# A change to a kernel

A Trainium2 kernel in Tile. Each change is traced through the code before it is run; then its result is given, and at the end why.

## The inputs

From the reference program:

~~~python
D_MODEL = 2048
BATCH = 1
SEQ = 256
DEPTH = 1
S5_WIDTH = D_MODEL // 2
S5_GROUP = 16
S5_GROUPS = S5_WIDTH // S5_GROUP
S5_STATE = 64
S5_DT_MIN = 0.001
S5_DT_MAX = 0.1
DN_HEADS = 8
DN_DK = 128
DN_DV = 128
DN_QK_WIDTH = DN_HEADS * DN_DK
DN_V_WIDTH = DN_HEADS * DN_DV
DN_CONV = 4
DN_CHUNK = 64
DN_DT_MIN = 0.001
DN_DT_MAX = 0.1
FFN_DIM = 5632
FFN_CONV = 3
NORM_EPS = 1e-6
OFF_U = S5_WIDTH
OFF_QKV = OFF_U + 2 * DN_QK_WIDTH + DN_V_WIDTH
OFF_Z = OFF_QKV + DN_V_WIDTH
OFF_BETA = OFF_Z + DN_HEADS
OFF_ALPHA = OFF_BETA + DN_HEADS
OFF_GS = OFF_ALPHA + D_MODEL
N_IN = OFF_GS + D_MODEL
SPLITS = [OFF_U, OFF_QKV, OFF_Z, OFF_BETA, OFF_ALPHA, OFF_GS]
kernel_name = "hybrid_s5_gdn_convffn"
~~~

The reference program's inputs, by name, type and shape:

~~~text
x: float32 [1, 256, 2048]
mix_norm_w: float32 [1, 2048]
w_in: float32 [1, 2048, 9232]
s5_log_dt: float32 [1, 64]
s5_a_re: float32 [1, 64, 64]
s5_a_im: float32 [1, 64, 64]
s5_b_re: float32 [1, 64, 64, 16]
s5_b_im: float32 [1, 64, 64, 16]
s5_c_re: float32 [1, 64, 16, 64]
s5_c_im: float32 [1, 64, 16, 64]
s5_d: float32 [1, 1024]
s5_glu_w: float32 [1, 1024, 4096]
dn_conv_w: float32 [1, 4, 3072]
dn_a_log: float32 [1, 8]
dn_dt_bias: float32 [1, 8]
dn_norm_w: float32 [1, 128]
dn_proj_w: float32 [1, 1024, 2048]
w_out: float32 [1, 2048, 2048]
ffn_norm_w: float32 [1, 2048]
ffn_up: float32 [1, 2048, 11264]
ffn_conv_w: float32 [1, 3, 11264]
ffn_down: float32 [1, 5632, 2048]
final_norm_w: float32 [2048]
~~~

## The kernel

This version passes the check below. Parts that the changes do not touch are left out, as marked.

~~~python
import math
from contextlib import ExitStack
import numpy as np
import concourse.bass as bass
import concourse.tile as tile
from concourse import mybir
from concourse._compat import with_exitstack
F32 = mybir.dt.float32
F32R = mybir.dt.float32r
AF = mybir.ActivationFunctionType
ALU = mybir.AluOpType
AX = mybir.AxisListType
PSUM = bass.MemoryType.PSUM
T = 256
D = 2048
KD = D // 128
S5W = 1024
NCT = S5W // 128
NQ = 32
M2 = T // 2
H = 8
DK = 128
FF = 5632
NFF = FF // 128
EPS = 1e-6
MAGIC = 1.5 * 2.0 ** 23
TWO_PI = 2.0 * math.pi
# ... lines 28 to 30 left out
PI_IN = 3.1415925
TURN = 6.2831850
RATES = (1.5, 0.7, 1.0, 3.0)
EVAC = 2500
WARM = 8
NORM = (2.3, 2.0)
STEPS = (2, 4, 5, 3)
_C = {}
def _consts():
    cols = []
    off = 0
    def add(name, a):
        nonlocal off
        _C[name] = (off, off + a.shape[1])
        off += a.shape[1]
        cols.append(a.astype(np.float32))
    p = np.arange(128)
    r = p % 64
    par = p // 64
    c = np.arange(64)
    same = par[:, None] == par[None, :]
    add("ident", np.eye(128))
    add("e4", (p % 32 == 0)[:, None])
    add("sel", (p[:, None] % 16 == np.arange(16)[None, :]) & (p[:, None] < 32))
    first = off
    add("pw", np.stack([np.full(128, 0.5)] * 4 + [np.full(128, -0.5)] * 4, 1))
    add("i2", (r[:, None] == c[None, :]))
    add("neg", np.where(c[None, :] >= r[:, None], 0.0, -1e30))
    add("m1", ((r[:, None] % 2 == 0) & (c[None, :] == r[:, None] + 1)))
# ... lines 60 to 67 left out
    add("same", same)
    return first, second, np.ascontiguousarray(np.concatenate(cols, 1))
NCONST_A, NCONST_B, _CONST = _consts()
_W = (128, 9, 264, 96)
COLS = [(sum(_W[:i]), sum(_W[:i + 1])) for i in range(4)]
NCOL_A, NCOL_B, NCOL = (COLS[i][1] for i in (1, 2, 3))
def f32(ap):
    return ap.bitcast(F32)
@with_exitstack
def hybrid_trunk(ctx: ExitStack, tc: tile.TileContext, x, x_t, cols, s5_bc, w_in, s5_glu_w, dn_a_log, dn_dt_bias,
                 dn_proj_w, w_out, ffn_up, ffn_down, final_norm_w, consts, out):
    nc = tc.nc
    V, A, G, PE, SP = nc.vector, nc.scalar, nc.gpsimd, nc.tensor, nc.sync
    x, out = x[0], out[0]
    w_in, glu_w, dn_proj_w, w_out = w_in[0], s5_glu_w[0], dn_proj_w[0], w_out[0]
    ffn_up, ffn_down = ffn_up[0], ffn_down[0]
    base = ctx.enter_context(tc.tile_pool(name="base", bufs=1))
    wp = ctx.enter_context(tc.tile_pool(name="wp", bufs=2))
    ev = ctx.enter_context(tc.tile_pool(name="ev", bufs=2))
    pmm = ctx.enter_context(tc.tile_pool(name="pmm", bufs=4, space=PSUM))
    paux = ctx.enter_context(tc.tile_pool(name="paux", bufs=4, space=PSUM))
    def place(pool, n):
        G.memset(pool.tile([128, n], F32, name="place")[:, :1], 0.0)
    def aux():
        return paux.tile([128, 512], F32, tag="aux", name="aux")
    recent = {}
    extra = []
    turn = [0]
    ahead = []
    def load(w, kc, kk, c0, ncol):
        wr = wp.tile([128, kk, ncol], F32, tag="wr", name="wr", bufs=3)
        with tc.high_priority(offset=3000):
            SP.dma_start(wr, w[kc * 128:(kc + kk) * 128, c0:c0 + ncol].rearrange("(k p) c -> p k c", p=128))
        return wr
    def load_split(w, kc, kk, c0, ncol):
        wr = ahead.pop(0) if ahead else load(w, kc, kk, c0, ncol)
        parts = []
        hk = kk // 2
        for i in range(2):
            turn[0] += 1
            pool = extra[0] if extra and turn[0] % 6 >= 4 else wp
            nb = 2 if pool is not wp else 4
            wh = pool.tile([128, hk, ncol], F32R, tag="wh", name="wh", bufs=nb)
            wl = pool.tile([128, hk, ncol], F32R, tag="wl", name="wl", bufs=nb)
            with tc.high_priority(offset=2000):
                A.copy(wh, wr[:, i * hk:(i + 1) * hk])
                recent["split"] = V.tensor_tensor(wl, wr[:, i * hk:(i + 1) * hk], f32(wh), op=ALU.subtract)
            parts.append((wh, wl))
        return [(h[:, k], l[:, k]) for h, l in parts for k in range(hk)]
    def bank():
        return pmm.tile([128, 512], F32, tag="mm", name="mm")
    def stream(w, kt, c0, ncol, acts, on_tile, first_ct=None, halves=True, bank=bank):
        nt = ncol // 128
        ct0 = c0 // 128 if first_ct is None else first_ct
        kk = min(kt, 1024 // ncol)
        ps = [bank() for _ in range(nt)]
        for kc in range(0, kt, kk):
            for k, (wh, wl) in enumerate(load_split(w, kc, kk, c0, ncol)):
                kg = kc + k
                first, last = kg == 0, kg == kt - 1
                for j in range(nt):
                    cs = slice(j * 128, (j + 1) * 128)
                    if halves:
                        PE.matmul(ps[j], wh[:, cs], acts[:, kg, :], start=first, stop=False)
                    else:
                        PE.matmul(ps[j][:, :T], wh[:, cs], acts[:, kg, :T], start=first, stop=False)
                        PE.matmul(ps[j][:, :T], wh[:, cs], acts[:, kg, T:], start=False, stop=False)
                    recent["mm"] = PE.matmul(ps[j][:, :T], wl[:, cs], acts[:, kg, :T], start=False, stop=last)
            yield
        for j in range(nt):
            on_tile(ct0 + j, ps[j])
    def stream_tok(w, kt, c0, acts, on_block, col0=None, tail=0):
        ps = [bank() for _ in range(2)]
        def mms(kc, wt, h, out=None, cols=slice(0, 512), first=False):
            out = ps[h] if out is None else out
            for k, (wh, wl) in enumerate(wt):
                kg = kc + k
                hi = acts[:, kg, 128 * h:128 * (h + 1)]
                lo = acts[:, kg, T + 128 * h:T + 128 * (h + 1)]
                PE.matmul(out, hi, wh[:, cols], start=(kg == 0 or (first and k == 0)), stop=False)
                PE.matmul(out, hi, wl[:, cols], start=False, stop=False)
                PE.matmul(out, lo, wh[:, cols], start=False, stop=(kg == kt - 1))
        c = c0 if col0 is None else col0
        late = []
        for kc in range(0, kt, 2):
# ... lines 153 to 162 left out
        if not tail:
            on_block(c, 1, ps[1])
            return
        rest = bank()[:, :256]
        for kc, wt in late[-2:]:
            mms(kc, wt, 1, ps[1][:, :256], slice(0, 256))
        for kc, wt in late[-2:]:
            mms(kc, wt, 1, rest, slice(256, 512), kc == late[-2][0])
        on_block(c, 1, ps[1][:, :256])
        on_block(c + 256, 1, ps[1][:, 256:], rest)
    def evac(ps, dst):
        tmp = ev.tile([128, T], F32, tag="evt", name="evt")
        A.copy(tmp, ps[:, T:])
        V.tensor_tensor(dst, ps[:, :T], tmp, op=ALU.add)
    def split(src, hi, lo):
        A.copy(hi, src)
        V.tensor_tensor(lo, src, f32(hi), op=ALU.subtract)
    def chain(*gens):
        for g in gens:
            yield from g
    def blocks(w, kt, c0, c1, acts, on_tile, first_ct=None, halves=True):
        for c in range(c0, c1, 256):
            yield from stream(w, kt, c, 256, acts, on_tile,
                              None if first_ct is None else first_ct + (c - c0) // 128, halves)
    def blocks_tok(w, kt, c0, c1, acts, on_block):
        for c in range(c0, c1, 512):
            yield from stream_tok(w, kt, c, acts, on_block, c - c0)
    later = []
    def defer(steps, f):
        later.append([steps, f])
    def drive(main, aux_gen=None, rate=1.0):
        acc = 0.0
        for _ in main:
            due = [e for e in later if e[0] <= 1]
            later[:] = [[n - 1, f] for n, f in later if n > 1]
            for _, f in due:
                f()
            if aux_gen is not None:
                acc += rate
                while acc >= 1.0:
                    acc -= 1.0
                    next(aux_gen, None)
    def drain(gen):
        for _ in gen:
            pass
    pcol = base.tile([128, NCOL_A], F32, name="pcol")
    cmix, cd = (pcol[:, a:b] for a, b in COLS[:2])
    cst = base.tile([128, NCONST_A], F32, name="cst")
    half_pi = base.tile([128, 1], F32, name="half_pi")
    mh = base.tile([128, 2], F32, name="mh")
    rs = base.tile([128, 2], F32, name="rs")
    rb = base.tile([128, T], F32, name="rb")
    hbuf = base.tile([128, KD, 2 * T], F32R, tag="h", name="h1")
    p1stack = ExitStack()
    p1 = p1stack.enter_context(tc.tile_pool(name="p1", bufs=1))
    xt = p1.tile([128, KD, T], F32, tag="g16a", name="xt")
    xv = x_t.rearrange("(k p) t -> p k t", p=128)
    def C(name):
        a, b = _C[name]
        return cst[:, a:b]
    ident = C("ident")
    V.memset(half_pi, math.pi / 2)
    V.memset(mh, -0.5)
    p2stack = ExitStack()
    p2 = p2stack.enter_context(tc.tile_pool(name="p2", bufs=1))
    kq = p2.tile([128, 2, 4, 4, 2, 64], F32, name="kq")
    vv = p2.tile([128, 4, 4, 2, 64], F32, name="vv")
    zt = p2.tile([128, 4, 4, 2, 64], F32, name="zt")
    ustack = ExitStack()
    u = ustack.enter_context(tc.tile_pool(name="up", bufs=1)).tile([128, NCT, 2, M2], F32, name="u")
    s5stack = ExitStack()
    s5 = s5stack.enter_context(tc.tile_pool(name="s5", bufs=1))
    prm = s5.tile([128, NCOL - NCOL_B], F32, name="prm")
    lr, li, ldt = prm[:, :32], prm[:, 32:64], prm[:, 64:96]
    with tc.high_priority(offset=10000):
        last = None
        def then(dst, src):
            nonlocal last
            if last is None:
                last = SP.dma_start(dst, src)
            else:
                with tc.issue_after(last.ins):
                    last = SP.dma_start(dst, src)
        def then_w(k, n=2):
            nonlocal last
            if n == 2:
                ahead.append(wp.tile([128, 2, 512], F32, tag="wr", name="wr", bufs=3))
            then(ahead[-1][:, k % 2:k % 2 + n], w_in[k * 128:(k + n) * 128, :512].rearrange("(k p) c -> p k c", p=128))
        ahead.append(wp.tile([128, 2, 512], F32, tag="wr", name="wr", bufs=3))
        then_w(0, 1)
        then(xt[:, 0:2], xv[:, 0:2])
        then(pcol, cols[:, :NCOL_A])
        then_w(1, 1)
        then(prm, cols[:, NCOL_B:])
        then(xt[:, 2:4], xv[:, 2:4])
        then_w(2)
# ... lines 259 to 263 left out
        then_w(8)
        then(cst, consts[:, :NCONST_A])
        then(xt[:, 12:16], xv[:, 12:16])
    scr0 = s5.tile([128, 4096], F32, tag="scr", name="scr0")
    pos = [0]
    def sl(n, *dims):
        a = scr0[:, pos[0]:pos[0] + n]
        pos[0] += n
        return a
    eb, dt, lrdt, mag, th = (sl(32) for _ in range(5))
    ones = zt.rearrange("p n h g s -> p (n h g s)")[:, :128]
    dg0 = zt.rearrange("p n h g s -> p (n h g s)")[:, 128:384]
# ... lines 276 to 279 left out
    G.tensor_tensor(dt, eb, ldt, op=ALU.pow)
    def split_x(k):
        w = cmix[:, 96 + k:97 + k]
        A.activation(hbuf[:, k, :T], xt[:, k], AF.Copy, scale=w)
        V.scalar_tensor_tensor(hbuf[:, k, T:], xt[:, k], w, f32(hbuf[:, k, :T]), op0=ALU.mult, op1=ALU.subtract)
    def warm_up():
        ps = aux()
        for _ in range(WARM):
            PE.matmul(ps[:, :128], ones, ones, start=True, stop=True)
    warm_up()
    def norm_x():
        ps = aux()
        for k in range(KD):
            split_x(k)
            if k % 2:
                A.activation(sqx[:, T * (k - 1):T * (k + 1)], xt[:, k - 1:k + 1].rearrange("p k t -> p (k t)"), AF.Square)
            if k == KD - 1:
                with tc.issue_after(recent["mm"].ins):
                    for i in range(KD):
                        r = slice(32 * (i % 4), 32 * (i % 4) + 32)
                        PE.matmul(ps[r, :T], ones[:, :32], sqx[:, T * i:T * (i + 1)], start=(i < 4), stop=(i >= KD - 4),
                                  skip_group_check=True, tile_position=(0, 32 * (i % 4)))
            if k == 5:
                V.tensor_tensor(lrdt, lr, dt, op=ALU.mult)
# ... lines 304 to 308 left out
        for _ in range(2):
            yield
        ps = aux()
        for h in range(2):
            PE.matmul(ps[:, h:h + 1], tot[:, 128 * h:128 * (h + 1)], C("e4"), start=True, stop=True)
        with tc.high_priority(offset=1000):
            V.tensor_scalar(rs, ps[:, :2], 1.0 / D, EPS, op0=ALU.mult, op1=ALU.add)
            recent["rs"] = G.tensor_tensor(rs, rs, mh, op=ALU.pow)
        for _ in range(3):
            yield
        with tc.high_priority(offset=1000):
            for h in range(2):
                A.activation(dg0[:, 128 * h:128 * (h + 1)], ident, AF.Copy, scale=rs[:, h:h + 1])
        ps = aux()
        PE.matmul(ps[:, :T], ones, dg0, start=True, stop=True)
        recent["rb"] = A.copy(rb, ps[:, :T])
        while not waiting:
            yield
        for ct, ps in waiting:
            on_u(ct, ps)
        yield
    bx = s5.tile([128, NCT, 2, 2, 128], F32, name="bx")
    ct_ = s5.tile([128, 4, NCT, 128], F32, name="ct")
    ht = s5.tile([128, NCT, 128], F32, name="ht")
    lo_t = s5.tile([128, NQ, 16], F32, name="lo_t")
    hi_t = s5.tile([128, NQ, 8], F32, name="hi_t")
    col = s5.tile([128, 5, NQ], F32, name="col")
    us = s5.tile([128, NCT, 2, M2], F32, name="us")
    def s5_prep():
        bn = s5.tile([128, 2, NQ, 16], F32, tag="X", name="bn")
        SP.dma_start(bn.rearrange("p i q h -> p i (q h)"), s5_bc[:, :2])
        n0, hl, ll = sl(32), sl(32), sl(32)
        V.tensor_scalar(n0, th, 1.0 / TWO_PI, MAGIC, op0=ALU.mult, op1=ALU.add)
        V.tensor_scalar(n0, n0, MAGIC, None, op0=ALU.subtract)
        V.scalar_tensor_tensor(hl, n0, -C1, th, op0=ALU.mult, op1=ALU.add)
        V.scalar_tensor_tensor(hl, n0, -C2, hl, op0=ALU.mult, op1=ALU.add)
        V.tensor_scalar(ll, n0, -C3, None, op0=ALU.mult)
        yield
        hk, nk, lk, ang = (sl(256).rearrange("p (j q) -> p j q", j=8) for _ in range(4))
        for j in range(8):
            V.tensor_scalar(hk[:, j], hl, float(2 ** j), None, op0=ALU.mult)
            V.tensor_scalar(lk[:, j], ll, float(2 ** j), None, op0=ALU.mult)
        yield
        V.tensor_scalar(nk, hk, 1.0 / TWO_PI, MAGIC, op0=ALU.mult, op1=ALU.add)
        V.tensor_scalar(nk, nk, MAGIC, None, op0=ALU.subtract)
        V.scalar_tensor_tensor(hk, nk, -C1, hk, op0=ALU.mult, op1=ALU.add)
        V.scalar_tensor_tensor(hk, nk, -C2, hk, op0=ALU.mult, op1=ALU.add)
        yield
        V.scalar_tensor_tensor(lk, nk, -C3, lk, op0=ALU.mult, op1=ALU.add)
        V.tensor_tensor(ang, hk, lk, op=ALU.add)
        V.tensor_scalar(ang, ang, PI_IN, -PI_IN, op0=ALU.min, op1=ALU.max)
        yield
        ab, sn, cs, sh = (sl(32) for _ in range(4))
        V.scalar_tensor_tensor(ab, ang[:, 0], -1.0, ang[:, 0], op0=ALU.mult, op1=ALU.max)
        with tc.issue_after(recent["rb"].ins):
            A.activation(sn, ang[:, 0], AF.Sin)
        A.activation(cs, ab, AF.Sin, bias=half_pi, scale=-1.0)
        A.activation(sh, ang[:, 0], AF.Sin, scale=0.5)
        tn = nk
        V.tensor_scalar(tn, ang, 1.0 / TWO_PI, None, op0=ALU.mult)
        for tab, j0, nb in ((lo_t, 1, 4), (hi_t, 5, 3)):
            V.memset(tab[:, :, 0:1], 0.0)
            for k in range(nb):
                n = 2 ** k
                V.tensor_tensor(tab[:, :, n:2 * n], tab[:, :, :n], tn[:, j0 + k, :, None].to_broadcast([128, NQ, n]), op=ALU.add)
            wrap = sl(NQ * 2 ** nb).rearrange("p (q n) -> p q n", q=NQ)
            V.tensor_scalar(wrap, tab, MAGIC, None, op0=ALU.add)
            V.tensor_scalar(wrap, wrap, MAGIC, None, op0=ALU.subtract)
            V.tensor_tensor(tab, tab, wrap, op=ALU.subtract)
            yield
        ar, ai, m2, cr, ci = (col[:, i, :] for i in range(5))
        yield
        with tc.issue_after(recent["split"].ins):
            V.tensor_tensor(ar, mag, cs, op=ALU.mult)
            V.tensor_tensor(ai, mag, sn, op=ALU.mult)
            V.tensor_tensor(m2, mag, mag, op=ALU.mult)
            nr, t0, den = sl(32), sl(32), sl(32)
            V.tensor_tensor(t0, sh, sh, op=ALU.mult)
            V.scalar_tensor_tensor(t0, t0, 2.0, mag, op0=ALU.mult, op1=ALU.mult)
            V.scalar_tensor_tensor(nr, mag, -1.0, t0, op0=ALU.add, op1=ALU.subtract)
        V.tensor_tensor(den, lr, lr, op=ALU.mult)
        V.tensor_tensor(t0, li, li, op=ALU.mult)
        V.tensor_tensor(den, den, t0, op=ALU.add)
        V.reciprocal(den, den)
        yield
        V.tensor_tensor(cr, nr, lr, op=ALU.mult)
        V.tensor_tensor(t0, ai, li, op=ALU.mult)
        V.tensor_tensor(cr, cr, t0, op=ALU.add)
        V.tensor_tensor(cr, cr, den, op=ALU.mult)
        V.tensor_tensor(ci, ai, lr, op=ALU.mult)
        V.tensor_tensor(t0, nr, li, op=ALU.mult)
        V.tensor_tensor(ci, ci, t0, op=ALU.subtract)
        V.tensor_tensor(ci, ci, den, op=ALU.mult)
        yield
        t1 = s5.tile([128, NQ, 16], F32, tag="tmp", name="t1", bufs=2)
        t2 = s5.tile([128, NQ, 16], F32, tag="tmp", name="t2", bufs=2)
        def cmul(o, i, f_re, f_im):
            fr = f_re[:, :, None].to_broadcast([128, NQ, 16])
            fi = f_im[:, :, None].to_broadcast([128, NQ, 16])
            V.tensor_tensor(t1, i[0], fr, op=ALU.mult)
            V.tensor_tensor(t2, i[1], fi, op=ALU.mult)
            V.tensor_tensor(o[0], t1, t2, op=ALU.subtract)
            yield
            V.tensor_tensor(t1, i[0], fi, op=ALU.mult)
            V.tensor_tensor(t2, i[1], fr, op=ALU.mult)
            V.tensor_tensor(o[1], t1, t2, op=ALU.add)
            yield
        bni = [bn[:, i] for i in range(2)]
        bbi = [sl(512).rearrange("p (q h) -> p q h", q=NQ) for _ in range(2)]
        yield from cmul(bbi, bni, cr, ci)
        yield from cmul(bni, bbi, ar, ai)
        bm = p1.tile([128, 2, NQ, 2, 2, 16], F32, tag="g16a", name="bm")
        with tc.issue_after(recent["rs"].ins):
            G.memset(bm, 0.0)
        for i in range(2):
            for e, src in enumerate((bni[i], bbi[i])):
                for r in range(2):
                    A.copy(bm[64 * r:64 * r + 64, i, :, e, r, :], src[64 * r:64 * r + 64])
        for _ in range(STEPS[0]):
            yield
        for c in range(NCT):
            ps = aux()
            for s in range(2):
                for i in range(2):
                    o = 256 * s + 128 * i
                    PE.transpose(ps[:, o:o + 128], bm[:, i, 4 * c + 2 * s:4 * c + 2 * s + 2].rearrange("p q e r h -> p (q e r h)"), ident)
            A.copy(bx[:, c].rearrange("p s i n -> p (s i n)"), ps)
            if c % 2:
                yield
        cn = s5.tile([128, 2, NQ, 16], F32, tag="tab", name="cn")
        SP.dma_start(cn.rearrange("p i q h -> p i (q h)"), s5_bc[:, 2:])
        G.memset(ct_[:, :2], 0.0)
        for i in range(2):
            for r in range(2):
                A.activation(ct_[64 * r:64 * r + 64, i].rearrange("p c (q r h) -> p (c q) r h", q=4, r=2)[:, :, r], cn[64 * r:64 * r + 64, i],
                             AF.Copy, scale=1.0 - 2.0 * i)
        yield
        cv = [ct_[:, i].rearrange("p c (q s) -> p (c q) s", q=4) for i in range(4)]
        for q0 in range(0, NQ, 16):
            q = slice(q0, q0 + 16)
            t1 = s5.tile([128, 16, 32], F32, tag="tmp", name="t1", bufs=2)
            t2 = s5.tile([128, 16, 32], F32, tag="tmp", name="t2", bufs=2)
            fr = ar[:, q, None].to_broadcast([128, 16, 32])
            fi = ai[:, q, None].to_broadcast([128, 16, 32])
            V.tensor_tensor(t1, cv[0][:, q], fr, op=ALU.mult)
            V.tensor_tensor(t2, cv[1][:, q], fi, op=ALU.mult)
            V.tensor_tensor(cv[2][:, q], t1, t2, op=ALU.add)
            yield
            V.tensor_tensor(t1, cv[1][:, q], fr, op=ALU.mult)
            V.tensor_tensor(t2, cv[0][:, q], fi, op=ALU.mult)
            V.tensor_tensor(cv[3][:, q], t1, t2, op=ALU.subtract)
            yield
        G.memset(ht, 0.0)
        ps = aux()
        for c in range(NCT):
            for pr in range(4):
                q = 4 * c + pr
                for i in range(2):
                    PE.matmul(ps[32 * pr:32 * pr + 32, 32 * c:32 * c + 32],
                              bm[:, i, q, 1].rearrange("p r h -> p (r h)"), cv[i][:, q],
                              start=(i == 0), stop=(i == 1), tile_position=(0, 32 * pr))
        for pr in range(4):
            A.copy(ht[32 * pr:32 * pr + 32, :, 32 * pr:32 * pr + 32],
                   ps[32 * pr:32 * pr + 32, :256].rearrange("p (c s) -> p c s", c=NCT))
        yield
    def s5_tile(c):
        scr = s5.tile([128, 4, 1024], F32, tag="scr", name="scr")
        av, bv, zv, wv = (scr[:, i, :].rearrange("p (q i m) -> p q i m", q=4, i=2) for i in range(4))
        tab = s5.tile([128, 2, 4, M2], F32, tag="tab", name="tab")
        tn = s5.tile([128, 4, 8, 16], F32, tag="tmp", name="tn", bufs=2)
        rn = s5.tile([128, 4, 8, 16], F32, tag="tmp", name="rn", bufs=2)
        q4 = slice(4 * c, 4 * c + 4)
        V.tensor_tensor(tn, hi_t[:, q4, :, None].to_broadcast([128, 4, 8, 16]),
                        lo_t[:, q4, None, :].to_broadcast([128, 4, 8, 16]), op=ALU.add)
        V.tensor_scalar(rn, tn, MAGIC, None, op0=ALU.add)
        V.scalar_tensor_tensor(tn, rn, MAGIC, tn, op0=ALU.subtract, op1=ALU.subtract)
        A.activation(rn, tn, AF.Abs)
        A.activation(tab[:, 0].rearrange("p q m -> p (q m)"), rn.rearrange("p q a b -> p (q a b)"), AF.Sin,
                     bias=half_pi, scale=-TURN)
        A.activation(tab[:, 1].rearrange("p q m -> p (q m)"), tn.rearrange("p q a b -> p (q a b)"), AF.Sin, scale=-TURN)
        yield
        pss = [aux() for _ in range(2)]
        for s in range(2):
            for i in range(2):
                for b in range(2):
                    rows = slice(64 * b, 64 * b + 64)
                    PE.matmul(pss[b][:, 256 * s + 128 * i:256 * s + 128 * i + 128], bx[rows, c, s, i, :], us[rows, c, s, :],
                              start=True, stop=True)
        for b in range(2):
            pv = pss[b].rearrange("p (s i m) -> p s i m", s=2, i=2)
            V.tensor_tensor(av[:, b::2], pv, tab[:, 0, b::2, None, :].to_broadcast([128, 2, 2, M2]), op=ALU.mult)
            V.tensor_tensor(bv[:, b::2], pv, tab[:, 1, b::2, None, :].to_broadcast([128, 2, 2, M2]), op=ALU.mult)
            yield
        V.tensor_tensor(zv[:, :, 0], av[:, :, 0], bv[:, :, 1], op=ALU.add)
        V.tensor_tensor(zv[:, :, 1], av[:, :, 1], bv[:, :, 0], op=ALU.subtract)
        yield
        for pr in range(4):
            m2 = col[:, 2, 4 * c + pr:4 * c + pr + 1].to_broadcast([128, M2])
            for i in range(2):
                V.tensor_tensor_scan(wv[:, pr, i], m2, zv[:, pr, i], 0.0, ALU.mult, ALU.add)
            if pr % 2:
                yield
        X = s5.tile([128, 2, 4, M2 + 1], F32, tag="X", name="X")
        G.memset(X[:, :, :, 0:1], 0.0)
        V.tensor_tensor(av, wv, tab[:, 0, :, None, :].to_broadcast([128, 4, 2, M2]), op=ALU.mult)
        yield
        V.tensor_tensor(bv, wv, tab[:, 1, :, None, :].to_broadcast([128, 4, 2, M2]), op=ALU.mult)
        yield
        V.tensor_tensor(X[:, 0, :, 1:], av[:, :, 0], bv[:, :, 1], op=ALU.subtract)
        V.tensor_tensor(X[:, 1, :, 1:], bv[:, :, 0], av[:, :, 1], op=ALU.add)
        yield
        ps = aux()
        for e in range(2):
            for i in range(3 - e):
                for pr in range(4):
                    r = slice(32 * pr, 32 * pr + 32)
                    if i < 2:
                        lhs, rhs = ct_[:, (2 if e == 0 else 0) + i, c, r], X[:, i, pr, e:e + M2]
                    else:
                        lhs, rhs = ht[:, c, r], u[:, c, 0, :]
                    PE.matmul(ps[r, M2 * e:M2 * (e + 1)], lhs, rhs, start=(i == 0), stop=(i == 2 - e),
                              skip_group_check=True, tile_position=(0, 32 * pr))
        uc = u[:, c].rearrange("p e m -> p (e m)")
        V.scalar_tensor_tensor(uc, uc, cd[:, c:c + 1], ps[:, :T], op0=ALU.mult, op1=ALU.add)
        yield
    def s5_all():
        yield from s5_prep()
        for c in range(NCT):
            yield from s5_tile(c)
    def on_u(ct, ps):
        with tc.high_priority(offset=EVAC):
            V.tensor_tensor(u[:, ct].rearrange("p e m -> p m e"), ps[:, :T].rearrange("p (m e) -> p m e", e=2),
                            rb.rearrange("p (m e) -> p m e", e=2), op=ALU.mult)
        if ct % 4 == 3:
            cs = slice(ct - 3, ct + 1)
            for s in range(2):
                for b in range(2):
                    for e in range(2):
                        pr = 2 * s + b
                        G.dma_start(us[64 * b + 32 * e:64 * b + 32 * e + 32, cs, s, :], u[32 * pr:32 * pr + 32, cs, e, :])
    waiting = []
    def on_u_late(ct, ps):
        waiting.append((ct, ps))
    def chunked(t, hd):
        return t[:, :, hd % 4, hd // 4, :]
    def by_chunk(ap):
        return ap.rearrange("p (n s) -> p n s", n=4)
    def on_qkv(ct, ps):
        c = ct - 8
        pad = ev.tile([128, 3 + T], F32, tag="pad", name="pad")
        G.memset(pad[:, :3], 0.0)
        with tc.high_priority(offset=EVAC):
            V.tensor_tensor(pad[:, 3:], ps[:, :T], rb, op=ALU.mult)
        acc = ev.tile([128, T], F32, tag="cacc", name="cacc")
        A.activation(acc, pad[:, 3:], AF.Copy, scale=cmix[:, 72 + c:73 + c])
        for k in (2, 1, 0):
            V.scalar_tensor_tensor(acc, pad[:, k:k + T], cmix[:, 24 * k + c:24 * k + c + 1], acc, op0=ALU.mult, op1=ALU.add)
        A.activation(chunked(kq[:, 1 - c // 8] if c < 16 else vv, c % 8), by_chunk(acc), AF.Silu)
    def on_z(ct, ps):
        tmp = ev.tile([128, T], F32, tag="evt", name="evt")
        with tc.high_priority(offset=EVAC):
            V.tensor_tensor(tmp, ps[:, :T], rb, op=ALU.mult)
        A.activation(chunked(zt, ct - 32), by_chunk(tmp), AF.Silu)
    nx = norm_x()
    for _ in range(4):
        next(nx)
    s5g = chain(nx, s5_all())
    drive(stream(w_in, KD, 0, 512, hbuf, on_u_late, halves=False), nx, NORM[0])
    drive(stream(w_in, KD, 512, 256, hbuf, on_u, halves=False, bank=aux), s5g, NORM[1])
    drive(stream(w_in, KD, 768, 256, hbuf, on_u, halves=False), s5g, RATES[0])
    drive(blocks(w_in, KD, 1024, 4096, hbuf, on_qkv, halves=False), s5g, RATES[1])
    drive(blocks(w_in, KD, 4096, 5120, hbuf, on_z, halves=False), s5g, RATES[2])
    g1 = p1.tile([128, 2, D], F32, tag="g16a", name="g1")
    def gate(dst):
        def f(c0, h, ps):
            recent["sig"] = A.activation(dst[:, h, c0:c0 + 512], ps, AF.Sigmoid, scale=rs[:, h:h + 1])
        return f
    drive(blocks_tok(w_in, KD, 5136, 7184, hbuf, gate(g1)), s5g, RATES[2])
    drain(s5g)
    s5stack.close()
    rstack = ExitStack()
    rp_ = rstack.enter_context(tc.tile_pool(name="rp", bufs=1, side="right"))
    ys5 = rp_.tile([128, NCT, 2 * T], F32R, name="ys5")
    ydn = rp_.tile([128, H, 2 * T], F32R, name="ydn")
    g2 = rp_.tile([128, 2, D], F32, name="g2")
    place(rp_, 24)
    with tc.issue_after(recent["sig"].ins):
        for c in range(NCT):
            y = ev.tile([128, T], F32, tag="cacc", name="yg")
# ... lines 598 to 600 left out
    dn = p2stack.enter_context(tc.tile_pool(name="dn", bufs=1))
    gt = dn.tile([128, 16], F32, name="gt")
    bt = dn.tile([128, 16], F32, name="bt")
    eg = dn.tile([128, 4, 16], F32, name="eg")
    neg_eg = dn.tile([128, 16], F32, name="neg_eg")
    dtab = dn.tile([128, 16, 64], F32, name="dtab")
    st = dn.tile([128, 2, 4, 128], F32, name="st")
    cst2 = dn.tile([128, NCONST_B - NCONST_A], F32, name="cst2")
    sums = dn.tile([128, 4, 128], F32, tag="vn", name="sums")
    same = ev.tile([128, 128], F32, tag="pad", name="same")
    vec = dn.tile([128, 2, H], F32, name="vec")
    SP.dma_start(cst2, consts[:, NCONST_A:NCONST_B])
    SP.dma_start(sums.rearrange("p i n -> p (i n)"), consts[:, NCONST_B:NCONST_B + 512])
    SP.dma_start(same, consts[:, NCONST_B + 512:])
    SP.dma_start(vec[:, 0], dn_a_log[0:1].to_broadcast([128, H]))
    SP.dma_start(vec[:, 1], dn_dt_bias[0:1].to_broadcast([128, H]))
    def K(name):
        a, b = _C[name]
        return cst2[:, a - NCONST_A:b - NCONST_A]
    def stream_ba():
        ps = bank()
        wr = wp.tile([128, KD, 16], F32, tag="wr", name="wr", bufs=3)
        SP.dma_start(wr, w_in[:, 5120:5136].rearrange("(k p) c -> p k c", p=128))
        for kc in range(0, KD, 4):
            wb = wp.tile([128, 4, 128], F32R, tag="wh", name="wb", bufs=4)
            G.memset(f32(wb[:, :, 32:]), 0.0)
            split(wr[:, kc:kc + 4], wb[:, :, :16], wb[:, :, 16:32])
            for k in range(4):
                PE.matmul(ps, wb[:, k, :], hbuf[:, kc + k, :], start=(kc + k == 0), stop=(kc + k == KD - 1))
            yield
        recent["ba"] = ps
    def decays(ps):
        bap = ev.tile([128, T], F32, tag="cacc", name="bap")
        A.copy(bap[:32], ps[:32, T:])
        V.tensor_tensor(bap[:32], ps[:32, :T], bap[:32], op=ALU.add)
        V.tensor_tensor(bap[:32], bap[:32], rb[:32], op=ALU.mult)
        for _ in range(STEPS[1]):
            yield
        na = dn.tile([128, 1, H], F32, name="na")
        A.activation(na[:, 0], vec[:, 0], AF.Exp)
        pt = aux()
        for n in range(4):
            for g in range(2):
                PE.matmul(pt[64 * g:64 * g + 64, 16 * n:16 * (n + 1)], bap[:32, 64 * n:64 * n + 64], C("sel")[:32], start=True, stop=True)
        pv = pt[:, :64].rearrange("p (n s e) -> p n s e", n=4, s=2)
        w = dn.tile([128, 16, 4, H], F32, tag="o", name="w")
        xa, m, ab, e, s, s2, p, t, b = (w[:, i] for i in range(9))
        A.activation(b, pv[:, :, 0, :], AF.Exp, scale=-1.0)
        V.tensor_scalar(b, b, 1.0, None, op0=ALU.add)
        V.tensor_tensor(xa, pv[:, :, 1, :], vec[:, 1:2].to_broadcast([128, 4, H]), op=ALU.add)
        V.tensor_scalar(m, xa, 0.0, None, op0=ALU.max)
        V.scalar_tensor_tensor(ab, xa, -1.0, xa, op0=ALU.mult, op1=ALU.max)
        A.activation(e, ab, AF.Exp, scale=-1.0)
        V.tensor_scalar(t, e, 2.0, None, op0=ALU.add)
        V.reciprocal(t, t)
        V.tensor_tensor(s, e, t, op=ALU.mult)
        V.tensor_tensor(s2, s, s, op=ALU.mult)
# ... lines 658 to 660 left out
        V.scalar_tensor_tensor(p, p, 1.0, s, op0=ALU.add, op1=ALU.mult)
        V.scalar_tensor_tensor(m, p, 2.0, m, op0=ALU.mult, op1=ALU.add)
        g4, b4 = (a.rearrange("p (n h) -> p n h", n=4) for a in (gt, bt))
        for g in range(2):
            r, hs = slice(64 * g, 64 * g + 64), slice(4 * g, 4 * g + 4)
            V.reciprocal(b4[r], b[r, :, hs])
            V.scalar_tensor_tensor(g4[r], m[r, :, hs], -1.0, na[r, :, hs].to_broadcast([64, 4, 4]), op0=ALU.mult, op1=ALU.mult)
        for _ in range(STEPS[2]):
            yield
        pc = aux()
        for i in range(4):
            PE.matmul(pc[:, 16 * i:16 * (i + 1)], sums[:, i, :], gt, start=True, stop=True)
        gc = dn.tile([128, 16], F32, name="gc")
        A.activation(eg.rearrange("p i n -> p (i n)"), pc[:, :64], AF.Exp)
        V.tensor_copy(gc, pc[:, :16])
        V.tensor_scalar(neg_eg, eg[:, 0], -1.0, None, op0=ALU.mult)
        for q in range(2):
            gb = gc[:, 8 * q:8 * q + 8, None].to_broadcast([128, 8, 64])
            dg = dn.tile([128, 8, 64], F32, tag="vs", name="dg", bufs=2)
            V.tensor_tensor(dg, K("i2")[:, None, :].to_broadcast([128, 8, 64]), gb, op=ALU.mult)
            yield
            pd = aux()
            PE.matmul(pd, same, dg.rearrange("p h c -> p (h c)"), start=True, stop=True)
            t = dn.tile([128, 8, 64], F32, tag="o", name="t")
            V.tensor_tensor(t, pd.rearrange("p (h c) -> p h c", h=8), gb, op=ALU.subtract)
            V.tensor_tensor(t, t, K("neg")[:, None, :].to_broadcast([128, 8, 64]), op=ALU.add)
            A.activation(dtab[:, 8 * q:8 * q + 8], t, AF.Exp)
    def h4(ap):
        return ap.rearrange("p (h c) -> p h c", h=4)
    def bc4(ap, n):
        return ap[:, :, None].to_broadcast([ap.shape[0], 4, n])
    def cat(ap):
        return ap.rearrange("p h c -> p (h c)")
    held = {}
    rows = [slice(64 * g, 64 * g + 64) for g in range(2)]
    tbs = [dn.tile([128, 4, 128], F32, name=f"tb{i}") for i in range(2)]
    xbs = [dn.tile([128, 4, 128], F32, name=f"xb{i}") for i in range(3)]
    for t in tbs + xbs:
        G.memset(t, 0.0)
    def dn_pre(n):
        i4 = slice(4 * n, 4 * n + 4)
        sm = dn.tile([128, 6, 8], F32, tag="sm", name="sm", bufs=4)
        ssq, rp, brk, f_ = (sm[:, i] for i in range(4))
        ke = dn.tile([128, 4, 128], F32, tag="ke", name="ke", bufs=3)
        for i in range(2):
            ps = aux()
            for h in range(4):
                PE.transpose(ps[:, 128 * h:128 * (h + 1)], kq[:, i, n, h].rearrange("p g s -> p (g s)"), ident)
            sq = ev.tile([128, 128], F32, tag="pad", name="sq")
            for h in range(4):
# ... lines 711 to 714 left out
        V.tensor_scalar(ssq, ssq, EPS, None, op0=ALU.add)
# ... lines 716 to 718 left out
        yield
        ps = aux()
        for h in range(4):
            for g in range(2):
                PE.matmul(ps[64 * g:64 * g + 64, 128 * h:128 * (h + 1)], kq[:, 0, n, h, g], kq[:, :, n, h, g],
                          start=True, stop=True)
        par = n % 2
        tb, xb = tbs[par], xbs[n % 3]
        at = dn.tile([128, 4, 64], F32, tag="at", name="at", bufs=3)
        tm = dn.tile([128, 4, 64], F32, tag=f"nm{par}", name="tm")
# ... lines 729 to 735 left out
        def cb(name):
            return K(name)[:, None, :].to_broadcast([128, 4, 64])
        def transpose_nm():
            xm = ev.tile([128, 4, 64], F32, tag="cacc", name="xm")
            V.transpose(cat(xm), cat(nm))
            for g in range(2):
                A.copy(xb[rows[g], :, 64 * g:64 * g + 64], xm[rows[g]])
        def even(t, b):
            return t.rearrange("p h (j t b) -> p h j t b", t=2, b=b)[:, :, :, 0]
        def mm(lhs, rhs):
            ps = aux()
            for h in range(4):
                PE.matmul(ps[32 * h:32 * h + 32, :128], lhs[:, h], rhs[:, h], start=True, stop=True, tile_position=(0, 32 * h))
            return ps[:, :128]
        def turned(t):
            ps = aux()
            PE.transpose(ps[:, :128], t, ident)
            return ps[:, :128]
        def evens(b):
            ne = dn.tile([128, 4, 32], F32, tag=f"pm{par}", name="ne")
            A.copy(ne.rearrange("p h (j b) -> p h j b", b=b), even(nm, b))
            return ne
        xm = ev.tile([128, 4, 64], F32, tag="cacc", name="xm")
        V.tensor_tensor(xm, tm, cb("m1"), op=ALU.mult)
        V.tensor_tensor(xm, cb("i2"), xm, op=ALU.subtract)
        nm = dn.tile([128, 4, 64], F32, tag=f"nm{par}", name="nm")
# ... lines 762 to 765 left out
        for b in (2, 4, 8, 16, 32):
# ... lines 767 to 770 left out
            pt = ev.tile([128, 128], F32, tag="evt", name="pt")
# ... lines 772 to 774 left out
            pm = dn.tile([128, 4, 32], F32, tag=f"pm{par}", name="pm")
            A.copy(cat(pm), turned(pt))
            yield
            if b < 32:
                qt = ev.tile([128, 128], F32, tag="evt", name="qt")
# ... lines 780 to 795 left out
        vs = dn.tile([128, 4, 128], F32, tag="vs", name="vs", bufs=2)
        ps = aux()
# ... lines 798 to 802 left out
    def dn_loop(n):
        sm, ke, at, xb, vs = held.pop(n)
        brk = sm[:, 2]
        o = dn.tile([128, 4, 128], F32, tag="o", name="o") if n < 3 else tbs[0]
        vn = dn.tile([128, 4, 128], F32, tag="vn", name="vn")
# ... lines 808 to 823 left out
        ps = aux()
# ... lines 825 to 841 left out
        ps = aux()
# ... lines 843 to 854 left out
    def dn_out(n, sm, o, y):
        f_, so, tt = (sm[:, i] for i in range(3, 6))
        sq = ev.tile([128, 128], F32, tag="pad", name="sq")
# ... lines 858 to 863 left out
        for _ in range(STEPS[3]):
# ... lines 865 to 868 left out
        ps = aux()
        for h in range(4):
            PE.transpose(ps[:, 128 * h:128 * (h + 1)], o[:, h, :], ident)
        if y is None:
            y = dn.tile([128, 4, 128], F32, tag="vn", name="y")
# ... lines 874 to 878 left out
    def together(*gens):
        gens = list(gens)
        while gens:
            gens = [g for g in gens if next(g, StopIteration) is not StopIteration]
            for _ in range(3):
                yield
    def dn_loops():
        for n in range(4):
            while n not in held:
                yield
            yield from dn_loop(n)
    outs = []
    def dn_outs():
        while not outs:
            yield
        yield from outs.pop()
    def dn_all():
        yield from together(chain(dn_pre(0), dn_pre(2)), chain(dn_pre(1), dn_pre(3)), dn_loops(), dn_outs())
    def on_a(c0, h, ps):
        g = g1[:, h, c0:c0 + 512]
        V.tensor_tensor(g, g, ps, op=ALU.mult)
    def on_b(c0, h, ps):
        tmp = ev.tile([128, 512], F32, tag="wide", name="wide", bufs=1)
        A.activation(tmp, ps, AF.Sigmoid)
        g = g1[:, h, c0:c0 + 512]
        V.tensor_tensor(g, g, tmp, op=ALU.mult)
# ... lines 905 to 910 left out
    mgp = p1stack.enter_context(tc.tile_pool(name="mgp", bufs=1))
    place(mgp, 112)
    mg = mgp.tile([128, KD, 2 * T], F32R, name="mg")
    def on_dp(c0, h, ps):
        g, m = g2[:, h, c0:c0 + 512], g1[:, h, c0:c0 + 512]
        V.tensor_tensor(g, g, ps, op=ALU.mult)
        V.tensor_tensor(m, m, g, op=ALU.add)
        def turn_over():
            pt = aux()
            for j in range(4):
                PE.transpose(pt[:, 128 * j:128 * (j + 1)], g1[:, h, c0 + 128 * j:c0 + 128 * (j + 1)], ident)
            c = c0 // 128
            split(h4(pt), mg[:, c:c + 4, 128 * h:128 * (h + 1)], mg[:, c:c + 4, T + 128 * h:T + 128 * (h + 1)])
        defer(1 + h, turn_over)
    drive(blocks_tok(dn_proj_w, 8, 0, D, ydn, on_dp))
    rstack.close()
    fs = ctx.enter_context(tc.tile_pool(name="fs", bufs=1, side="right"))
    x1 = fs.tile([128, 2, D], F32, name="x1")
    h2 = base.tile([128, KD, 2 * T], F32R, tag="h", name="h2")
    ssx = fs.tile([128, 2, 5], F32, name="ssx")
    rr = fs.tile([128, 5], F32, name="rr")
    r2b = fs.tile([128, T], F32, name="r2b")
    ones = fs.tile([128, 128], F32, name="ones")
    fnw = fs.tile([128, D], F32, name="fnw")
    cff = fs.tile([128, 3, 88], F32, name="cff")
    sqs = fs.tile([128, 512], F32, name="sqs")
# ... lines 937 to 940 left out
    def residual(c0, h, ps, rest=None):
        n = ps.shape[1]
        b = c0 // 512 + c0 % 512 // 256
        xs = x1[:, h, c0:c0 + n]
        V.tensor_tensor(xs, ps, xs, op=ALU.add)
        if rest is not None:
            V.tensor_tensor(xs, rest, xs, op=ALU.add)
        A.activation(sqs[:, :n], xs, AF.Square, accum_out=ssx[:, h, b:b + 1])
        return xs
    def on_out(c0, h, ps):
        residual(c0, h, ps)
        def turn_over():
            pt = aux()
            for j in range(4):
                PE.transpose(pt[:, 128 * j:128 * (j + 1)], x1[:, h, c0 + 128 * j:c0 + 128 * (j + 1)], ident)
            for j in range(4):
                ct = c0 // 128 + j
                w = cmix[:, 112 + ct:113 + ct]
                hi = h2[:, ct, 128 * h:128 * (h + 1)]
                A.activation(hi, pt[:, 128 * j:128 * (j + 1)], AF.Copy, scale=w)
                V.scalar_tensor_tensor(h2[:, ct, T + 128 * h:T + 128 * (h + 1)], pt[:, 128 * j:128 * (j + 1)], w, f32(hi), op0=ALU.mult, op1=ALU.subtract)
        defer(1 + h if c0 < D - 512 else 1, turn_over)
    def token_scale(h):
        V.tensor_reduce(rr[:, h:h + 1], ssx[:, h, :4], axis=AX.X, op=ALU.add)
        V.tensor_scalar(rr[:, h:h + 1], rr[:, h:h + 1], 1.0 / D, EPS, op0=ALU.mult, op1=ALU.add)
        G.tensor_tensor(rr[:, 2 + h:3 + h], rr[:, h:h + 1], mh[:, :1], op=ALU.pow)
    for c in range(0, D, 512):
        drive(stream_tok(w_out, KD, c, mg, on_out))
    dg = fs.tile([128, 2, 128], F32, name="dg")
    def scale_all():
        for h in range(2):
            token_scale(h)
        for h in range(2):
            V.tensor_scalar(dg[:, h, :], ident, rr[:, 2 + h:3 + h], None, op0=ALU.mult)
    def spread():
        pt = aux()
        PE.matmul(pt[:, :T], ones, dg.rearrange("p h c -> p (h c)"), start=True, stop=True)
        V.tensor_copy(r2b, pt[:, :T])
# ... lines 979 to 981 left out
    fl = ctx.enter_context(tc.tile_pool(name="fl", bufs=1))
    place(fl, 112)
    ac = fl.tile([128, NFF, 2 * T], F32R, name="ac")
    def conv3(ct, ps, dst):
        pad = ev.tile([128, 3 + T], F32, tag="pad", name="pad")
        G.memset(pad[:, :2], 0.0)
        tmp = ev.tile([128, T], F32, tag="evt", name="evt")
        evac(ps, tmp)
        V.tensor_tensor(pad[:, 2:2 + T], tmp, r2b, op=ALU.mult)
        A.activation(dst, pad[:, 2:2 + T], AF.Copy, scale=cff[:, 2, ct:ct + 1])
        for k in (1, 0):
            V.scalar_tensor_tensor(dst, pad[:, k:k + T], cff[:, k, ct:ct + 1], dst, op0=ALU.mult, op1=ALU.add)
    sil = {}
    def on_up(ct, ps):
        if ct < NFF:
            a = fl.tile([128, T], F32, tag="upa", name="upa", bufs=4)
            conv3(ct, ps, a)
            A.activation(a, a, AF.Silu)
            sil[ct] = a
        else:
            v = ev.tile([128, T], F32, tag="cacc", name="upv")
            conv3(ct, ps, v)
            V.tensor_tensor(v, sil.pop(ct - NFF), v, op=ALU.mult)
            split(v, ac[:, ct - NFF, :T], ac[:, ct - NFF, T:])
# ... lines 1006 to 1011 left out
    def on_down(c0, h, ps, rest=None):
# ... lines 1013 to 1038 left out
_INS = ["x", "x_t", "cols", "s5_bc", "w_in", "s5_glu_w", "dn_a_log", "dn_dt_bias", "dn_proj_w", "w_out", "ffn_up",
# ... lines 1040 to 1042 left out
    def by_row(v):
        return v.reshape(-1, 128).T
    def by_pair(v):
        return v.reshape(NQ, 128).T
    def by_state(v):
        return v.reshape(NQ, 2, 64, 16).transpose(1, 2, 0, 3).reshape(128, 1, NQ * 16)
# ... lines 1049 to 1059 left out
def kernel(**inputs):
# ... lines 1061 to 1066 left out
    for name, a in lay_out(inputs).items():
        arrays[f"in_{name}_dram"] = a
        args.append(nc.dram_tensor(f"in_{name}_dram", a.shape, _mybir.dt.from_np(a.dtype), kind="ExternalInput").ap())
    args.append(nc.dram_tensor("out_0_dram", (1, T, D), F32, kind="ExternalOutput").ap())
# ... lines 1071 to 1075 left out
~~~

## The check

Each version is built for the chip and then run in the instruction-level simulator with its race detector on. The run must end, and the outputs must be finite and agree with the reference within bounds. A version can fail by a data race, a semaphore race, a deadlock, NaN or inf, wrong values, a read of memory that it has not written, or a refusal by the build. The simulator fills memory that was never written with NaN and refuses most reads of bytes that still belong to an earlier tile. Tile gives a tile its slot at its first write; tiles of one tag take their slots in the order in which the code first writes them, while other ready work may be reordered; a deadlock over slots is found when the kernel is built.

## Change 1, to the kernel above

~~~diff
--- before.py
+++ after.py
@@ -85,11 +85,20 @@
     wp = ctx.enter_context(tc.tile_pool(name="wp", bufs=2))
     ev = ctx.enter_context(tc.tile_pool(name="ev", bufs=2))
     pmm = ctx.enter_context(tc.tile_pool(name="pmm", bufs=4, space=PSUM))
-    paux = ctx.enter_context(tc.tile_pool(name="paux", bufs=4, space=PSUM))
+    paux = ctx.enter_context(tc.tile_pool(name="paux", bufs=2, space=PSUM))
     def place(pool, n):
         G.memset(pool.tile([128, n], F32, name="place")[:, :1], 0.0)
+    half = [None]
+    def pair():
+        half[0] = None
+        return paux.tile([128, 2, 512], F32, tag="aux", name="aux")
     def aux():
-        return paux.tile([128, 512], F32, tag="aux", name="aux")
+        if half[0] is None:
+            t = pair()
+            half[0] = t
+            return t[:, 0]
+        t, half[0] = half[0], None
+        return t[:, 1]
     recent = {}
     extra = []
     turn = [0]
@@ -327,16 +336,25 @@
         for ct, ps in waiting:
             on_u(ct, ps)
         yield
-    bx = s5.tile([128, NCT, 2, 2, 128], F32, name="bx")
+    bx = s5.tile([128, NCT, 2, 2, 64], F32, name="bx")
+    i2 = s5.tile([128, 64], F32, name="i2")
     ct_ = s5.tile([128, 4, NCT, 128], F32, name="ct")
     ht = s5.tile([128, NCT, 128], F32, name="ht")
     lo_t = s5.tile([128, NQ, 16], F32, name="lo_t")
     hi_t = s5.tile([128, NQ, 8], F32, name="hi_t")
     col = s5.tile([128, 5, NQ], F32, name="col")
     us = s5.tile([128, NCT, 2, M2], F32, name="us")
+    def units():
+        for s in range(2):
+            for b in range(2):
+                for r in range(2):
+                    o = 32 * (2 * b + (r ^ s))
+                    yield s, b, r, slice(o, o + 32), slice(64 * r, 64 * r + 64)
     def s5_prep():
         bn = s5.tile([128, 2, NQ, 16], F32, tag="X", name="bn")
         SP.dma_start(bn.rearrange("p i q h -> p i (q h)"), s5_bc[:, :2])
+        a, b = _C["i2"]
+        SP.dma_start(i2, consts[:, a:b])
         n0, hl, ll = sl(32), sl(32), sl(32)
         V.tensor_scalar(n0, th, 1.0 / TWO_PI, MAGIC, op0=ALU.mult, op1=ALU.add)
         V.tensor_scalar(n0, n0, MAGIC, None, op0=ALU.subtract)
@@ -414,27 +432,28 @@
             V.tensor_tensor(o[1], t1, t2, op=ALU.add)
             yield
         bni = [bn[:, i] for i in range(2)]
-        bbi = [sl(512).rearrange("p (q h) -> p q h", q=NQ) for _ in range(2)]
-        yield from cmul(bbi, bni, cr, ci)
-        yield from cmul(bni, bbi, ar, ai)
-        bm = p1.tile([128, 2, NQ, 2, 2, 16], F32, tag="g16a", name="bm")
+        bt2 = p1.tile([128, 2, 2, NQ, 2, 16], F32, tag="g16a", name="bt2")
+        ab2, bm = bt2[:, 0], bt2[:, 1]
+        bbi = [ab2[:, i, :, 1] for i in range(2)]
         with tc.issue_after(recent["rs"].ins):
             G.memset(bm, 0.0)
+        yield from cmul(bbi, bni, cr, ci)
+        yield from cmul([ab2[:, i, :, 0] for i in range(2)], bbi, ar, ai)
         for i in range(2):
-            for e, src in enumerate((bni[i], bbi[i])):
-                for r in range(2):
-                    A.copy(bm[64 * r:64 * r + 64, i, :, e, r, :], src[64 * r:64 * r + 64])
+            for r in range(2):
+                A.copy(bm[64 * r:64 * r + 64, i, :, r, :], bbi[i][64 * r:64 * r + 64])
         for _ in range(STEPS[0]):
             yield
-        for c in range(NCT):
-            ps = aux()
-            for s in range(2):
+        for c in range(0, NCT, 2):
+            ps = pair()
+            pv = ps[:, :, :256].rearrange("p s (c i n) -> p s c i n", c=2, i=2)
+            for cc in range(2):
                 for i in range(2):
-                    o = 256 * s + 128 * i
-                    PE.transpose(ps[:, o:o + 128], bm[:, i, 4 * c + 2 * s:4 * c + 2 * s + 2].rearrange("p q e r h -> p (q e r h)"), ident)
-            A.copy(bx[:, c].rearrange("p s i n -> p (s i n)"), ps)
-            if c % 2:
-                yield
+                    for s, b, r, rows, cols in units():
+                        PE.matmul(pv[rows, s, cc, i], ab2[cols, i, 4 * (c + cc) + 2 * s + b].rearrange("p e h -> p (e h)"), i2[cols], start=True, stop=True,
+                                  tile_position=(64 * r, rows.start))
+            A.copy(bx[:, c:c + 2].rearrange("p c s i n -> p s c i n"), pv)
+            yield
         cn = s5.tile([128, 2, NQ, 16], F32, tag="tab", name="cn")
         SP.dma_start(cn.rearrange("p i q h -> p i (q h)"), s5_bc[:, 2:])
         G.memset(ct_[:, :2], 0.0)
@@ -465,7 +484,7 @@
                 q = 4 * c + pr
                 for i in range(2):
                     PE.matmul(ps[32 * pr:32 * pr + 32, 32 * c:32 * c + 32],
-                              bm[:, i, q, 1].rearrange("p r h -> p (r h)"), cv[i][:, q],
+                              bm[:, i, q].rearrange("p r h -> p (r h)"), cv[i][:, q],
                               start=(i == 0), stop=(i == 1), tile_position=(0, 32 * pr))
         for pr in range(4):
             A.copy(ht[32 * pr:32 * pr + 32, :, 32 * pr:32 * pr + 32],
@@ -487,17 +506,16 @@
                      bias=half_pi, scale=-TURN)
         A.activation(tab[:, 1].rearrange("p q m -> p (q m)"), tn.rearrange("p q a b -> p (q a b)"), AF.Sin, scale=-TURN)
         yield
-        pss = [aux() for _ in range(2)]
+        pss = [pair() for _ in range(2)]
+        for i in range(2):
+            for s, b, r, rows, cols in units():
+                PE.matmul(pss[s][cols, b, 128 * i:128 * i + 128], bx[rows, c, s, i, :], us[rows, c, s, :],
+                          start=True, stop=True, tile_position=(rows.start, 64 * r))
         for s in range(2):
-            for i in range(2):
-                for b in range(2):
-                    rows = slice(64 * b, 64 * b + 64)
-                    PE.matmul(pss[b][:, 256 * s + 128 * i:256 * s + 128 * i + 128], bx[rows, c, s, i, :], us[rows, c, s, :],
-                              start=True, stop=True)
-        for b in range(2):
-            pv = pss[b].rearrange("p (s i m) -> p s i m", s=2, i=2)
-            V.tensor_tensor(av[:, b::2], pv, tab[:, 0, b::2, None, :].to_broadcast([128, 2, 2, M2]), op=ALU.mult)
-            V.tensor_tensor(bv[:, b::2], pv, tab[:, 1, b::2, None, :].to_broadcast([128, 2, 2, M2]), op=ALU.mult)
+            q2 = slice(2 * s, 2 * s + 2)
+            pv = pss[s][:, :, :256].rearrange("p b (i m) -> p b i m", i=2)
+            V.tensor_tensor(av[:, q2], pv, tab[:, 0, q2, None, :].to_broadcast([128, 2, 2, M2]), op=ALU.mult)
+            V.tensor_tensor(bv[:, q2], pv, tab[:, 1, q2, None, :].to_broadcast([128, 2, 2, M2]), op=ALU.mult)
             yield
         V.tensor_tensor(zv[:, :, 0], av[:, :, 0], bv[:, :, 1], op=ALU.add)
         V.tensor_tensor(zv[:, :, 1], av[:, :, 1], bv[:, :, 0], op=ALU.subtract)
@@ -544,8 +562,9 @@
             for s in range(2):
                 for b in range(2):
                     for e in range(2):
-                        pr = 2 * s + b
-                        G.dma_start(us[64 * b + 32 * e:64 * b + 32 * e + 32, cs, s, :], u[32 * pr:32 * pr + 32, cs, e, :])
+                        for r in range(2):
+                            o, i = 32 * (2 * b + (r ^ s)) + 16 * e, 32 * (2 * s + b) + 16 * r
+                            G.dma_start(us[o:o + 16, cs, s, :], u[i:i + 16, cs, e, :])
     waiting = []
     def on_u_late(ct, ps):
         waiting.append((ct, ps))
~~~

### Trace

1. Hunks in order.
 - `paux` goes from 4 one-bank slots to 2 slots. `pair()` makes `[128, 2, 512]` tiles of tag `aux`, and `aux()` hands out halves.
 - `bx` shrinks from 128 to 64 innermost columns. `i2` is new, and so is `units()`.
 - `s5_prep` loads `i2`.
 - `bt2` replaces `bm` under tag `g16a`, with views `ab2` and `bm`. `cmul` writes `ab2` directly, and the memset moves before it.
 - The transposes become tiled matmuls against `i2`, two `c` per pair.
 - The `ht` matmul indexes `bm[:, i, q]`.
 - `s5_tile` takes two pairs and 16 tiled matmuls, and its reads go by `s`.
 - `on_u` fills `us` by 16-partition DMAs.

2. Capacity. A pair is 2 x 512 x 4 = 4096 bytes, two banks. Two slots make 4 banks, and `pmm` takes 4 more, which gives 8. Each half is exactly one 2 KiB bank, so no matmul crosses a bank. `bx` falls from 8*2*2*128*4 = 16384 to 8192 bytes and `i2` adds 256. `bt2` has 2*2*32*2*16 = 4096 elements, as `bm` had (2*32*2*2*16). SBUF use falls.

3. Can the halves deadlock in the opening? `warm_up` takes P1[0], and the first `aux()` of `norm_x` takes P1[1]. The two later printed calls, after the sum of squares, take P2[0] and P2[1]. Lines 304 to 308 are left out. The first drive makes 8 trips at 2.3, so 18 steps plus 4 earlier give 22. The second drive's stream takes two halves. If both `norm_x` calls are done, these are P3[0] and P3[1], and P3 waits for P1, whose accessors are all earlier. If one call is still due, the stream holds P2[1] and P3[0] and the call takes P3[1], which needs no third slot. The stream makes 16/4 = 4 trips at rate 2.0, so 8 steps of `s5g`. At most 7 or 8 of them are in `s5_prep`, whose first `pair()` lies beyond its ninth yield. No further pair is wanted while the stream holds its banks.

4. Later holders. In `s5_prep` each pair is written and copied before its yield. In `s5_tile`, `pss = [pair() for _ in range(2)]` takes both slots and the second is read after a yield. The main streams of that phase use `bank()`, and `on_qkv`, `on_z` and `gate` take no aux tile. The next `ps = aux()` comes after both reads in code, so its slot is freed by earlier instructions. `pair()` may drop an unused half; that half has no accessors and delays no release. In `decays` and `turn_over` the printed uses follow allocation without three allocations between. A half-1 tile can now be held together with only two later `aux()` halves, against three before. The bodies of `dn_pre`, `dn_loop` and `dn_out` are partly left out, so their holds cannot be fully counted. The printed `mm` and `turned` allocate, write and return one tile each.

5. Are `i2`'s bytes right? `_C["i2"]` is a range in the full constants. It lies after `first`, so `cst` lacks it, but the DMA reads `consts` itself. `r == c` makes rows 64..127 a second identity. The DMA writes all 128 x 64 before any matmul that depends on it.

6. `ab2` and `bm`. `cmul(bbi, bni, cr, ci)` fills `ab2[:, i, :, 1]`, and the second fills `[:, i, :, 0]` from `bbi`. Inputs and outputs do not alias. The old code had e=0 as the product with (ar, ai) and e=1 as `bbi`, so the order is kept. `bm` is zeroed and then holds `bbi` at its own r half, which is the old `e=1` plane that `ht` reads. The first write of `bt2` waits for `xt`, whose printed readers are in `norm_x`, already traced. No reader of `xt` waits on the memset, so the moved memset makes no cycle.

7. `units()` by hand. s=0,b=0,r=0 gives rows 0:32, cols 0:64. s=0,b=0,r=1 gives rows 32:64, cols 64:128. A middle trip, s=1,b=0,r=0, gives rows 32:64, cols 0:64. The last, s=1,b=1,r=1, gives 2*1+(1^1)=2, rows 64:96, cols 64:128. For each s the four row slices cover 0..127.

8. The preparation matmul has lhsT `[64, 32]` at partition 64r, rhs `i2[cols]` `[64, 64]` at the same partition, and out `[32, 64]` at `rows`. Out[m, n] = ab2[64r+n, m], so partition 16e+h of its group holds the coefficient for state n of half r. The position `(64 * r, rows.start)` matches both starts. For each s, cc and i all 128 partitions are written, so the copy of `pv` (2x2x2x64 = 512 values) reads nothing unwritten. The target `p s c i n` has c step 256, s step 128 and i,n contiguous, and the source order is also s, c, i, n. That is four free dimensions, which fold to three, within the 4-D operand.

9. Could two row tiles collide in a bank? The Trainium skill's PSUM page says that different row tiles must not meet in one bank, and its measurement places the collision at one bank x quadrant; different quadrants of a bank ran clean for engine pairs. In preparation, bank s and quadrant 2b+(r^s) fix r, hence one row tile. In `s5_tile`, bank (s, b) and column half r fix `rows`, hence one row tile again. The separate bank for each s keeps each bank x quadrant to one row tile, and i=0 and i=1 repeat it. Two different row tiles do write one bank in disjoint quadrants, such as (0,0) and (32,64) in `pss[0]` bank 0. By the vendor's broader wording this stays a residual risk. Every matmul has start and stop True, and clearing bits leaves neighbouring data intact.

10. Does `us` agree with `bx`? The DMA puts channel 32*(2s+b)+16r+h, phase e, at partition 32*(2b+(r^s))+16e+h. For s=1,b=0,e=1,r=0, o = 48 and i = 64. `bx` rows 32:64 hold (e,h) for q=4c+2, and channels 64..79 belong to q=4c+2, r=0. Over b, e and r the targets cover all 128 partitions for each s. With M=64, K=32 the output is states 64r..64r+63, which equals the old block-diagonal product without its zero terms.

11. Reads in `s5_tile`. `pss[s][:, :, :256]` is b x i x m = 2x2x128, all written: per b both column halves, both i. `q2` is 2s+b, matching `av` and `tab`. VectorE gets one PSUM input and three free dimensions. Crossing two banks in one read is supported by the skill's Advanced page. Operand starts 0, 32, 64 and 96 are all legal row positions, and the 64-column outputs start at 0 or 64.

12. Weighing. Algebra, shapes, coverage and bank count close, and the printed slot lifetimes have no cycle. The riskiest new access is the pair of row tiles in one bank of `pss[s]`, closed at quadrant level by the column half `cols`. Aux holds in the omitted delta-net lines come second. The forecast is a pass.

Verdict before the run: it passes the check (chance of passing: 80 in 100).

### Result

The version passed the check. It also gave the right result on a Trainium2 chip.

## Why change 1 passed

A near version failed with a data race:

~~~text
PsumBankConflict: PSUM bank conflict (core 0): PE WRITE(aux_1072) and the earlier PE WRITE(aux_1072) both use PSUM bank 5, partitions 32-63, and nothing orders them: the earlier instruction is PE instruction #533 and engine PE is only synchronized with PE instructions through #483. PSUM collision: two Tensor Engine matmuls from different row tiles (stationary operands at SBUF partitions 64 and 0, tiling mode 64x32) write the same PSUM bank quadrant (partitions 32-63 and 32-63) without ordering. The PE array runs different row tiles of one tiling mode concurrently; on trn2 this is NRT error 1004 (PSUM_COLLISION) at 4 or more fp32 columns per matmul and silently wrong sums at 1-2 columns.
[cut]
~~~

From that version to this one:

~~~diff
--- before.py
+++ after.py
@@ -86,9 +86,18 @@
     ev = ctx.enter_context(tc.tile_pool(name="ev", bufs=2))
     pmm = ctx.enter_context(tc.tile_pool(name="pmm", bufs=4, space=PSUM))
-    paux = ctx.enter_context(tc.tile_pool(name="paux", bufs=4, space=PSUM))
+    paux = ctx.enter_context(tc.tile_pool(name="paux", bufs=2, space=PSUM))
     def place(pool, n):
         G.memset(pool.tile([128, n], F32, name="place")[:, :1], 0.0)
+    half = [None]
+    def pair():
+        half[0] = None
+        return paux.tile([128, 2, 512], F32, tag="aux", name="aux")
     def aux():
-        return paux.tile([128, 512], F32, tag="aux", name="aux")
+        if half[0] is None:
+            t = pair()
+            half[0] = t
+            return t[:, 0]
+        t, half[0] = half[0], None
+        return t[:, 1]
     recent = {}
     extra = []
@@ -437,12 +446,12 @@
             yield
         for c in range(0, NCT, 2):
-            ps = aux()
-            pv = ps.rearrange("p (c s i n) -> p c s i n", c=2, s=2, i=2)
+            ps = pair()
+            pv = ps[:, :, :256].rearrange("p s (c i n) -> p s c i n", c=2, i=2)
             for cc in range(2):
                 for i in range(2):
                     for s, b, r, rows, cols in units():
-                        PE.matmul(pv[rows, cc, s, i], ab2[cols, i, 4 * (c + cc) + 2 * s + b].rearrange("p e h -> p (e h)"), i2[cols], start=True, stop=True,
+                        PE.matmul(pv[rows, s, cc, i], ab2[cols, i, 4 * (c + cc) + 2 * s + b].rearrange("p e h -> p (e h)"), i2[cols], start=True, stop=True,
                                   tile_position=(64 * r, rows.start))
-            A.copy(bx[:, c:c + 2].rearrange("p c s i n -> p (c s i n)"), ps)
+            A.copy(bx[:, c:c + 2].rearrange("p c s i n -> p s c i n"), pv)
             yield
         cn = s5.tile([128, 2, NQ, 16], F32, tag="tab", name="cn")
@@ -498,13 +507,14 @@
         A.activation(tab[:, 1].rearrange("p q m -> p (q m)"), tn.rearrange("p q a b -> p (q a b)"), AF.Sin, scale=-TURN)
         yield
-        pss = [aux() for _ in range(2)]
+        pss = [pair() for _ in range(2)]
         for i in range(2):
             for s, b, r, rows, cols in units():
-                PE.matmul(pss[b][cols, 256 * s + 128 * i:256 * s + 128 * i + 128], bx[rows, c, s, i, :], us[rows, c, s, :],
+                PE.matmul(pss[s][cols, b, 128 * i:128 * i + 128], bx[rows, c, s, i, :], us[rows, c, s, :],
                           start=True, stop=True, tile_position=(rows.start, 64 * r))
-        for b in range(2):
-            pv = pss[b].rearrange("p (s i m) -> p s i m", s=2, i=2)
-            V.tensor_tensor(av[:, b::2], pv, tab[:, 0, b::2, None, :].to_broadcast([128, 2, 2, M2]), op=ALU.mult)
-            V.tensor_tensor(bv[:, b::2], pv, tab[:, 1, b::2, None, :].to_broadcast([128, 2, 2, M2]), op=ALU.mult)
+        for s in range(2):
+            q2 = slice(2 * s, 2 * s + 2)
+            pv = pss[s][:, :, :256].rearrange("p b (i m) -> p b i m", i=2)
+            V.tensor_tensor(av[:, q2], pv, tab[:, 0, q2, None, :].to_broadcast([128, 2, 2, M2]), op=ALU.mult)
+            V.tensor_tensor(bv[:, q2], pv, tab[:, 1, q2, None, :].to_broadcast([128, 2, 2, M2]), op=ALU.mult)
             yield
         V.tensor_tensor(zv[:, :, 0], av[:, :, 0], bv[:, :, 1], op=ALU.add)
~~~

The easiest break is two TensorE row tiles in one PSUM bank quadrant. In preparation, `units()` gives s=0, b=0, r=1 stationary partitions 64:128 and output partitions 32:64. It gives s=1, b=0, r=0 stationary partitions 0:64 and the same output partitions.

The near version put both values of `s` in one bank through `pv[rows, cc, s, i]`. Different columns do not help. Its message names this pattern: `aux_1072`, stationary partitions 64 and 0, mode 64x32, partitions 32-63.

Here `ps = pair()` and `pv[rows, s, cc, i]` give each `s` its own bank. Within a bank, `32 * (2 * b + (r ^ s))` then fixes r for each quadrant. In `s5_tile`, `pss[s][cols, b, ...]` gives each (s, b) a bank, and the column half fixes the row tile. The near `pss[b]` would have put row tiles 0 and 32 on partitions 0:64 of one bank. The printed message does not reach that pair.

The deciding rule, from the message and the PSUM page's measurement, is that unordered row tiles of one mode must not share a bank quadrant. The original kernel sent row tile `64 * b` to its own `pss[b]`. The chip run gave the right result.

The trace in hindsight. Step 9 decided it: it tied each bank and quadrant to one row tile in both matmul groups. Its doubt about row tiles in disjoint quadrants of one bank is settled for this kernel by the pass and the right chip result; the vendor's wording on the PSUM page is broader than the message's quadrant rule. Steps 3 and 4 rested partly on left-out lines of `norm_x` and the `dn_` bodies, and the successful build settles that no slot deadlock lies there.

To carry over. When a change packs tiled matmuls into PSUM, list row tile, mode, bank and output quadrant for every instruction, and check that no unordered pair from different row tiles of one mode shares a bank quadrant, even at disjoint columns.
